# A change to a kernel

A Trainium2 kernel in Tile for eight cores. Each change is traced through the code before it is run; then its result is given, and at the end why.

## The reference

~~~python
import math
import jax, jax.numpy as jnp
from jax import lax
import numpy as np
D_MODEL = 2048
BATCH = 1
SEQ = 1024
DEPTH = 1
CHUNK = 64
HEAD_DIM = 64
N_HEADS = 16
N_KV_HEADS = 2
GROUP = N_HEADS // N_KV_HEADS
ATTN_WIDTH = N_HEADS * HEAD_DIM
KV_WIDTH = N_KV_HEADS * HEAD_DIM
WINDOW = 128
WINDOW_CHUNKS = WINDOW // CHUNK
BAND = WINDOW_CHUNKS * CHUNK
N_BUCKETS = 32
MAX_DISTANCE = 128
CONV_WIDTH = D_MODEL // 2
CONV_K = 3
D_MIX = ATTN_WIDTH + CONV_WIDTH
SPLIT_SIZES = (ATTN_WIDTH, KV_WIDTH, KV_WIDTH, ATTN_WIDTH,
               CONV_WIDTH, CONV_WIDTH, CONV_WIDTH, CONV_WIDTH)
SPLIT_POINTS = tuple(int(s) for s in np.cumsum(SPLIT_SIZES)[:-1])
IN_COLS = int(sum(SPLIT_SIZES))
EPS = 1e-6
NEG = -1e30
kernel_name = "hymba_swa_sink_shortconv_t5bias"
def rmsnorm(x, w):
    xf = x.astype(jnp.float32)
    y = xf * lax.rsqrt(jnp.mean(xf * xf, axis=-1, keepdims=True) + EPS)
    return (y * w.astype(jnp.float32)).astype(x.dtype)
def t5_bucket(rel):
    n = -rel
    half = N_BUCKETS // 2
    ret = (n < 0).astype(np.int32) * half
    n = np.abs(n)
    max_exact = half // 2
    nf = np.maximum(n, 1).astype(np.float32)
    large = max_exact + (np.log(nf / max_exact) / math.log(MAX_DISTANCE / max_exact)
                         * (half - max_exact)).astype(np.int32)
    large = np.minimum(large, half - 1)
    return ret + np.where(n < max_exact, n, large).astype(np.int32)
def band_bias(rel_bias):
    i = np.arange(CHUNK)[:, None]
    j = np.arange(BAND)[None, :]
    rel = j - (WINDOW_CHUNKS - 1) * CHUNK - i
    bucket = jnp.asarray(t5_bucket(rel))
    b = jnp.take(rel_bias.astype(jnp.float32), bucket, axis=0)
    return jnp.transpose(b, (2, 0, 1)).reshape(N_KV_HEADS, GROUP, CHUNK, BAND)
def make_band(t):
    parts = []
    for s in reversed(range(WINDOW_CHUNKS)):
        if s == 0:
            parts.append(t)
        else:
            pad = [(0, 0)] * t.ndim
            pad[1] = (s, 0)
            parts.append(jnp.pad(t, pad)[:, :-s])
    return jnp.concatenate(parts, axis=2)
def swa_sink_attention(q, k, v, sinks, rel_bias):
    b_, s_, _ = q.shape
    nc = s_ // CHUNK
    q = q.reshape(b_, nc, CHUNK, N_KV_HEADS, GROUP, HEAD_DIM)
    kb = make_band(k.reshape(b_, nc, CHUNK, N_KV_HEADS, HEAD_DIM))
    vb = make_band(v.reshape(b_, nc, CHUNK, N_KV_HEADS, HEAD_DIM))
    logits = jnp.einsum('bnqkgd,bnskd->bnkgqs', q, kb).astype(jnp.float32)
    logits = logits * (1.0 / math.sqrt(HEAD_DIM)) + band_bias(rel_bias)[None, None]
    key_back = (WINDOW_CHUNKS - 1) - jnp.arange(BAND) // CHUNK
    valid = jnp.arange(nc)[:, None] >= key_back[None, :]
    logits = jnp.where(valid[None, :, None, None, None, :], logits, NEG)
    sink = sinks.astype(jnp.float32).reshape(1, 1, N_KV_HEADS, GROUP, 1, 1)
    m = jnp.maximum(jnp.max(logits, axis=-1, keepdims=True), sink)
    p = jnp.exp(logits - m)
    denom = jnp.sum(p, axis=-1, keepdims=True) + jnp.exp(sink - m)
    p = (p / denom).astype(vb.dtype)
    o = jnp.einsum('bnkgqs,bnskd->bnqkgd', p, vb)
    return o.reshape(b_, s_, ATTN_WIDTH)
def short_gated_conv(h, c_gate, b_gate, conv_w, conv_b):
    u = c_gate * h
    up = jnp.pad(u, ((0, 0), (CONV_K - 1, 0), (0, 0)))
    s_ = u.shape[1]
    y = conv_b
    for t in range(CONV_K):
        y = y + conv_w[t] * up[:, t:t + s_]
    return b_gate * y
def setup_float32(seed: int = 0) -> dict:
    key = jax.random.key(0)
    ks = jax.random.split(key, 9)
    f32 = jnp.float32
    x = jax.random.normal(ks[0], (BATCH, SEQ, D_MODEL), f32)
    norm_w = 1.0 + 0.02 * jax.random.normal(ks[1], (DEPTH, D_MODEL), f32)
    w_in = jax.random.normal(ks[2], (DEPTH, D_MODEL, IN_COLS), f32) * D_MODEL ** -0.5
    sinks = jax.random.normal(ks[3], (DEPTH, N_HEADS), f32)
    conv_w = jax.random.normal(ks[4], (DEPTH, CONV_K, CONV_WIDTH), f32) * CONV_K ** -0.5
    conv_b = 0.01 * jax.random.normal(ks[5], (DEPTH, CONV_WIDTH), f32)
    w_out = jax.random.normal(ks[6], (DEPTH, D_MIX, D_MODEL), f32) * D_MIX ** -0.5
    rel_bias = 0.5 * jax.random.normal(ks[7], (N_BUCKETS, N_HEADS), f32)
    final_norm_w = 1.0 + 0.02 * jax.random.normal(ks[8], (D_MODEL,), f32)
    return {"x": x, "norm_w": norm_w, "w_in": w_in, "sinks": sinks,
            "conv_w": conv_w, "conv_b": conv_b, "w_out": w_out,
            "rel_bias": rel_bias, "final_norm_w": final_norm_w}
def reference_float32(x, norm_w, w_in, sinks, conv_w, conv_b, w_out, rel_bias, final_norm_w):
    for l in range(DEPTH):
        hn = rmsnorm(x, norm_w[l])
        proj = jnp.einsum('bsd,de->bse', hn, w_in[l])
        q, k, v, g_attn, h, c_gate, b_gate, g_conv = jnp.split(proj, SPLIT_POINTS, axis=-1)
        attn = swa_sink_attention(q, k, v, sinks[l], rel_bias)
        conv = short_gated_conv(h, c_gate, b_gate, conv_w[l], conv_b[l])
        mixed = jnp.concatenate([attn * jax.nn.silu(g_attn),
                                 conv * jax.nn.silu(g_conv)], axis=-1)
        x = x + jnp.einsum('bse,ed->bsd', mixed, w_out[l])
    return rmsnorm(x, final_norm_w)
_drawn_inputs = setup_float32
def setup_float32(seed=0):
    import zlib
    import numpy as np
    out = dict(_drawn_inputs(seed))
    spreads = {}
    factors = {'norm_w': 3.449, 'sinks': 64.0, 'conv_b': 61.587, 'final_norm_w': 8.186, 'rel_bias': 5.706}
    for name, (base, spread) in spreads.items():
        noise = np.random.default_rng([zlib.crc32(name.encode()), seed]).standard_normal(out[name].shape)
        drawn = base * np.exp(spread * noise) if base else spread * noise
        out[name] = __import__('jax').numpy.asarray(drawn.astype(out[name].dtype))
    for name, factor in factors.items():
        out[name] = (out[name] * factor).astype(out[name].dtype)
    return out
def setup_inputs():
    return {k: jnp.asarray(v).astype(jnp.bfloat16) for k, v in setup_float32(0).items()}
def reference(**inputs):
    out = reference_float32(**{k: v.astype(jnp.float32) for k, v in inputs.items()})
    return jax.tree.map(lambda v: v.astype(jnp.bfloat16), out)
~~~

## The kernel

This version passes the check below. Lines that stand in the diff are not repeated here, as marked.

~~~python
import math
import numpy as np
import concourse.bass as bass
# ... lines 4 to 9 stand in the diff
ACTF = mybir.ActivationFunctionType
AX = mybir.AxisListType
D = 2048
KT = 16
HALO = 64
TOK = 512
EPS = 1e-6
NEG8 = -8e30
def input_shard_spec():
    q = ("core_b", "hbm")
    return {
        "w_out": (None, None, q),
        "sinks": (None, q),
        "conv_w": (None, None, q),
        "conv_b": (None, q),
        "rel_bias": (None, q),
        "final_norm_w": (q,),
    }
def _onehot():
    rel = np.arange(192) - 127
    n = -rel
    half, me = 16, 8
    ret = (n < 0).astype(np.int32) * half
    n = np.abs(n)
    nf = np.maximum(n, 1).astype(np.float32)
    large = me + (np.log(nf / me) / math.log(128 / me) * (half - me)).astype(np.int32)
    large = np.minimum(large, half - 1)
    b = ret + np.where(n < me, n, large).astype(np.int32)
# ... lines 38 to 103 stand in the diff
        nc.sync.dma_start(
# ... lines 105 to 236 stand in the diff
            nc.vector.tensor_reduce(mx[:], S[:], axis=AX.X, op=ALU.max)
            mm = wk.tile([128, 2, 2], F32, name="mm")
            nc.vector.scalar_tensor_tensor(
                mm[:], mx[:], 0.125, sinkf[:].unsqueeze(1).to_broadcast([128, 2, 2]), op0=ALU.mult, op1=ALU.max
            )
            nm = wk.tile([128, 2, 2], F32, name="nm")
            nc.vector.tensor_scalar(nm[:], mm[:], -1.0, None, op0=ALU.mult)
# ... lines 244 to 352 stand in the diff
~~~

## The check

Each version is built for the chip and then run in the instruction-level simulator with its race detector on. The run must end, and the outputs must be finite and agree with the reference within bounds. A version can fail by a data race, a semaphore race, a deadlock, NaN or inf, wrong values, a read of memory that it has not written, or a refusal by the build. The simulator fills memory that was never written with NaN and refuses most reads of bytes that still belong to an earlier tile. Tile gives a tile its slot at its first write; tiles of one tag take their slots in the order in which the code first writes them, while other ready work may be reordered; a deadlock over slots is found when the kernel is built.

## Change 1, to the kernel above

~~~diff
--- before.py
+++ after.py
@@ -4,6 +4,8 @@
 import concourse.tile as tile
 from concourse import mybir
 from concourse.masks import make_identity
+from concourse.libnrt import PhysicalAddress, get_dma_mask_from_physical, logical_to_physical_core_id
+from concourse.kernels.custom_comms.operand import DstId, remote_transfer
 BF = mybir.dt.bfloat16
 F32 = mybir.dt.float32
 ALU = mybir.AluOpType
@@ -38,66 +40,171 @@
     e = np.zeros((32, 192), np.float32)
     e[b, np.arange(192)] = 8.0
     return e
+HALF_GROUP = 4
+ENGINES = 16
+def _routes(parity):
+    phys = [logical_to_physical_core_id(lg, parity, trn_type="TRN2") for lg in range(128)]
+    table = {}
+    for lg, ps in enumerate(phys):
+        chip = lg - lg % 8
+        rank = lg % 8
+        first = chip + rank - rank % 4
+        taken, group = 0, []
+        for r in range(first, first + 4):
+            pd = phys[r]
+            free = get_dma_mask_from_physical(ps, pd) & ~taken
+            eng = [e for e in range(ENGINES) if free >> e & 1][:4]
+            assert len(eng) == 4
+            m = sum(1 << e for e in eng)
+            taken |= m
+            group.append((pd, m))
+        root = phys[chip]
+        table[ps] = (rank, group, (root, get_dma_mask_from_physical(ps, root)))
+    return table
 def kernel(tc, ins, outs):
     nc = tc.nc
     x, w_in = ins["x"], ins["w_in"]
     out = outs[0]
-    pid_sp = nc.sync.partition_id()
-    half_sp, cq_sp = pid_sp // 4, pid_sp % 4
-    pid_act = nc.scalar.partition_id()
-    cq_act = pid_act % 4
-    pid_v = nc.vector.partition_id()
-    half_v, cq_v = pid_v // 4, pid_v % 4
+    ET = mybir.EngineType
+    routes = [_routes(0), _routes(1)]
     with (
         tc.sbuf_pool(name="sb", bufs=1) as sb,
         tc.sbuf_pool(name="wk", bufs=2) as wk,
-        tc.sbuf_pool(name="wts", bufs=7) as wts,
         tc.psum_pool(name="ps", bufs=1) as ps,
         tc.tile_pool(name="dr", bufs=1, space=bass.MemoryType.DRAM) as dr,
+        tc.manual_schedule(engines={ET.PE, ET.SP}),
     ):
-        xT = sb.tile([128, KT, HALO + TOK], BF, name="xT")
-        seg = {"q": 0, "kv": 1024, "g": 1280, "h": 2304, "c": 3328, "b": 4352, "gc": 5376}
-        W = {}
-        for n in seg:
-            W[n] = wts.tile([128, KT, 256], BF, tag="w", name="w_" + n)
-        wv = w_in[0].rearrange("(k p) c -> p k c", p=128)
-        def load_w(n, k0, k1):
-            if n == "kv":
-                src = wv[:, k0:k1, 1024:1280]
-            else:
-                src = wv[:, k0:k1, bass.ds(cq_act * 256 + seg[n], 256)]
-            nc.scalar.dma_start(out=W[n][:, k0:k1, :], in_=src)
-        def load_x(k0, k1):
-            nc.sync.dma_start_transpose(
-                out=xT[:, k0:k1, HALO:],
-                in_=x[0][bass.ds(half_sp * 512, 512), 128 * k0 : 128 * k1],
-            )
+        warm = sb.tile([128, 512], BF, name="warm")
+        nc.vector.memset(warm[:], 0.0)
+        wps = ps.tile([128, 512], F32, tag="b7", name="wps")
+        for _ in range(9):
+            nc.tensor.matmul(wps[:], warm[:, 0:128], warm[:], start=True, stop=True)
         params = sb.tile([24, 128], BF, name="params")
         nc.scalar.dma_start(out=params[0:16, :], in_=ins["norm_w"][0].rearrange("(a b) -> a b", a=16))
         nc.scalar.dma_start(out=params[16:22, :], in_=ins["conv_w"][0].rearrange("t (a b) -> (t a) b", a=2))
         nc.scalar.dma_start(out=params[22:24, :], in_=ins["conv_b"][0].rearrange("(a b) -> a b", a=2))
+        pid_sp = nc.sync.partition_id()
+        half_sp, cq_sp = pid_sp // 4, pid_sp % 4
+        pid_v = nc.vector.partition_id()
+        half_v, cq_v = pid_v // 4, pid_v % 4
+        xT = sb.tile([128, KT, HALO + TOK], BF, name="xT")
+        Wkv = sb.tile([128, KT, 256], BF, tag="wA", name="Wkv")
+        Wq = sb.tile([128, KT, 256], BF, tag="wB", name="Wq")
+        Wg = sb.tile([128, KT, 2, 256], BF, tag="wC", name="Wg")
+        Wc = sb.tile([128, KT, 3, 256], BF, name="Wc")
+        wv = w_in[0].rearrange("(k p) c -> p k c", p=128)
+        w5 = w_in[0][:, 1280:6400].rearrange("(k p) (s c) -> p k s c", p=128, s=5)
+        csl = bass.ds(cq_sp * 256, 256)
         ks = [(0, 1), (1, 2), (2, 4), (4, 8), (8, 12), (12, 16)]
-        for k0, k1 in ks:
-            load_x(k0, k1)
-            for n in ("kv", "q", "g", "gc"):
-                load_w(n, k0, k1)
-        nc.sync.dma_start_transpose(
-            out=xT[:, :, 0:HALO], in_=x[0][bass.ds(half_sp * 448, 64), :]
-        )
-        for n in ("h", "c", "b"):
-            for k0, k1 in ((0, 8), (8, 16)):
-                load_w(n, k0, k1)
+        def load_x(k0, k1):
+            nc.sync.dma_start_transpose(
+                out=xT[:, k0:k1, HALO:], in_=x[0][bass.ds(half_sp * 512, 512), 128 * k0 : 128 * k1]
+            )
+        def load_kv(eng, k0, k1):
+            eng.dma_start(out=Wkv[:, k0:k1, :], in_=wv[:, k0:k1, 1024:1280])
+        load_kv(nc.scalar, 0, 2)
         relb = sb.tile([32, 4], BF, name="relb")
-        nc.sync.dma_start(out=relb[:], in_=ins["rel_bias"][:, :])
+        nc.gpsimd.dma_start(out=relb[:], in_=ins["rel_bias"][:, :])
         eh = nc.inline_tensor(_onehot(), name="t5_onehot")
         eh_sb = sb.tile([32, 192], F32, name="eh_sb")
-        nc.sync.dma_start(out=eh_sb[:], in_=eh[:, :])
+        nc.gpsimd.dma_start(out=eh_sb[:], in_=eh[:, :])
         sink = sb.tile([128, 2], BF, name="sink")
         for h in range(2):
             src = ins["sinks"][0].rearrange("(p h) -> h p", h=2)[h : h + 1, :]
-            nc.sync.dma_start(out=sink[64 * h : 64 * h + 64, :], in_=src.to_broadcast([64, 2]))
-        fw = sb.tile([128, 512], BF, name="fw")
-        nc.sync.dma_start(out=fw[:], in_=ins["final_norm_w"].rearrange("(a b) -> a b", a=1).to_broadcast([128, 512]))
+            nc.gpsimd.dma_start(out=sink[64 * h : 64 * h + 64, :], in_=src.to_broadcast([64, 2]))
+        identf = sb.tile([128, 128], F32, name="identf")
+        make_identity(nc, identf[:])
+        ident = sb.tile([128, 128], BF, name="ident")
+        nc.vector.tensor_copy(ident[:], identf[:])
+        ones = sb.tile([128, 2], F32, name="ones")
+        nc.vector.memset(ones[:], 1.0)
+        mhalf = sb.tile([128, 8], F32, name="mhalf")
+        nc.vector.memset(mhalf[:], -0.5)
+        epsb = sb.tile([128, 1], F32, name="epsb")
+        nc.vector.memset(epsb[:], EPS)
+        flags = sb.tile([128, 4], F32, name="flags")
+        nc.vector.memset(flags[:, 0:1], 0.0)
+        nc.vector.memset(flags[:, 1:2], 1.0)
+        nc.vector.memset(flags[:, 2:3], NEG8)
+        nc.vector.memset(flags[:, 3:4], 0.0)
+        keep = sb.tile([128, 1], F32, name="keep")
+        negm = sb.tile([128, 1], F32, name="negm")
+        pT_ps = ps.tile([128, 24], BF, tag="b7", name="pT_ps")
+        nc.tensor.transpose(pT_ps[:], params[:], ident[0:24, 0:24])
+        pT = sb.tile([128, 24], F32, name="pT")
+        nc.vector.tensor_copy(pT[:], pT_ps[:])
+        for gi, (k0, k1) in enumerate(ks):
+            load_x(k0, k1)
+            if k0 >= 2:
+                load_kv(nc.sync, k0, k1)
+            nc.sync.dma_start(out=Wq[:, k0:k1, :], in_=wv[:, k0:k1, csl])
+            if k1 - k0 == 1:
+                nc.sync.dma_start(out=Wg[:, k0, :, :], in_=w5[:, k0, 0:5:4, csl])
+            else:
+                for s in range(2):
+                    nc.sync.dma_start(out=Wg[:, k0:k1, s, :], in_=w5[:, k0:k1, 4 * s, csl])
+            if gi == 3:
+                nc.sync.dma_start_transpose(out=xT[:, :, 0:HALO], in_=x[0][bass.ds(half_sp * 448, 64), :])
+        relf = sb.tile([32, 4], F32, name="relf")
+        nc.vector.tensor_copy(relf[:], relb[:])
+        nc.vector.tensor_copy(keep[:], flags[:, bass.ds(half_v, 1)])
+        nc.vector.tensor_copy(negm[:], flags[:, bass.ds(half_v + 2, 1)])
+        t_sb = sb.tile([4, 192], BF, name="t_sb")
+        xs0 = sb.tile([128, 2, HALO + TOK], BF, name="xs0")
+        xs = [xs0[:, k] if k < 2 else xT[:, k] for k in range(KT)]
+        acc = sb.tile([128, HALO + TOK], F32, name="acc")
+        wkv = sb.tile([128, KT, 2, 64], BF, name="wkv")
+        P1 = [ps.tile([128, TOK], F32, tag=f"b{i}", name=f"p1_{i}") for i in range(7)]
+        def lhs1(i, k):
+            if i == 0:
+                return wkv[:, k, :, :].rearrange("p a b -> p (a b)")
+            j = (i - 1) % 2
+            if i < 3:
+                return Wq[:, k, 128 * j : 128 * j + 128]
+            return Wg[:, k, (i - 3) // 2, 128 * j : 128 * j + 128]
+        def mm1(i, k):
+            nc.tensor.matmul(P1[i][:], lhs1(i, k), xs[k][:, HALO:], start=(k == 0), stop=(k == KT - 1))
+        for k0, k1 in [(0, 2)] + ks[2:]:
+            nc.vector.tensor_copy(
+                wkv[:, k0:k1, :, :],
+                Wkv[:, k0:k1, :].rearrange("p k (s h c) -> p k s h c", s=2, h=2)[:, :, :, bass.ds(cq_v // 2, 1), :].rearrange("p k s o c -> p k s (o c)"),
+            )
+            for k in range(k0, k1):
+                nc.vector.tensor_scalar(xs[k][:, HALO:], xT[:, k, HALO:], pT[:, k : k + 1], None, op0=ALU.mult)
+                sq = wk.tile([128, TOK], F32, tag="w0", name="sq")
+                nc.scalar.activation(sq[:], xT[:, k, HALO:], ACTF.Square)
+                if k == 0:
+                    nc.vector.tensor_copy(acc[:, HALO:], sq[:])
+                else:
+                    nc.vector.tensor_add(acc[:, HALO:], acc[:, HALO:], sq[:])
+                if k < 12:
+                    for i in range(7):
+                        mm1(i, k)
+                if k == 3:
+                    t_ps = ps.tile([4, 192], F32, tag="b7", name="t_ps")
+                    nc.tensor.matmul(t_ps[:], relf[:], eh_sb[:], start=True, stop=True)
+                    nc.vector.tensor_copy(t_sb[:], t_ps[:])
+            if k0 == 8:
+                sqh = sb.tile([128, KT, HALO], F32, name="sqh")
+                nc.scalar.activation(sqh[:], xT[:, :, 0:HALO], ACTF.Square)
+                nc.vector.tensor_tensor(
+                    xs0[:, :, 0:HALO], xT[:, 0:2, 0:HALO], pT[:, 0:2].unsqueeze(2).to_broadcast([128, 2, HALO]), op=ALU.mult
+                )
+                nc.vector.tensor_tensor(
+                    xT[:, 2:, 0:HALO], xT[:, 2:, 0:HALO], pT[:, 2:KT].unsqueeze(2).to_broadcast([128, KT - 2, HALO]), op=ALU.mult
+                )
+                nc.vector.tensor_reduce(acc[:, 0:HALO], sqh[:].rearrange("p k t -> p t k"), axis=AX.X, op=ALU.add)
+        scr = dr.tile([4, 64, 192], BF, name="scr")
+        nc.sync.dma_start(out=scr[:], in_=t_sb[:].unsqueeze(1).to_broadcast([4, 64, 192]))
+        for k0, k1 in ((0, 8), (8, 16)):
+            for s in range(3):
+                nc.sync.dma_start(out=Wc[:, k0:k1, s, :], in_=w5[:, k0:k1, 1 + s, csl])
+        bias = sb.tile([128, 2, 2, 128], BF, name="bias")
+        sf = scr[:].rearrange("h i u -> h (i u)")
+        for p in range(2):
+            for h in range(2):
+                src = sf[2 * p + h : 2 * p + h + 1, 63 : 63 + 64 * 191].rearrange("o (i u) -> (o i) u", u=191)[:, 0:128]
+                nc.sync.dma_start(out=bias[64 * h : 64 * h + 64, 0, p, :], in_=src)
         wo = sb.tile([128, KT, 512], BF, name="wo")
         nc.sync.dma_start(out=wo[:], in_=ins["w_out"][0].rearrange("(k p) c -> p k c", p=128))
         xres = sb.tile([128, 4, 512], BF, name="xres")
@@ -105,132 +212,79 @@
             out=xres[:],
             in_=x[0][bass.ds(half_sp * 512, 512), bass.ds(cq_sp * 512, 512)].rearrange("(t p) c -> p t c", p=128),
         )
-        ident = sb.tile([128, 128], BF, name="ident")
-        make_identity(nc, ident[:])
-        ones = sb.tile([128, 128], F32, name="ones")
-        nc.vector.memset(ones[:], 1.0)
-        flags = sb.tile([128, 4], F32, name="flags")
-        nc.vector.memset(flags[:, 0:1], 0.0)
-        nc.vector.memset(flags[:, 1:2], 1.0)
-        nc.vector.memset(flags[:, 2:3], NEG8)
-        nc.vector.memset(flags[:, 3:4], 0.0)
-        keep = sb.tile([128, 1], F32, name="keep")
-        nc.vector.tensor_copy(keep[:], flags[:, bass.ds(half_v, 1)])
-        negm = sb.tile([128, 1], F32, name="negm")
-        nc.vector.tensor_copy(negm[:], flags[:, bass.ds(half_v + 2, 1)])
-        mhalf = sb.tile([128, 8], F32, name="mhalf")
-        nc.vector.memset(mhalf[:], -0.5)
-        epsb = sb.tile([128, 1], F32, name="epsb")
-        nc.vector.memset(epsb[:], EPS)
-        pT_ps = ps.tile([128, 24], BF, tag="b7", name="pT_ps")
-        nc.tensor.transpose(pT_ps[:], params[:], ident[0:24, 0:24])
-        pT = sb.tile([128, 24], F32, name="pT")
-        nc.vector.tensor_copy(pT[:], pT_ps[:])
-        relf = sb.tile([32, 4], F32, name="relf")
-        nc.vector.tensor_copy(relf[:], relb[:])
-        t_ps = ps.tile([4, 192], F32, tag="b7", name="t_ps")
-        nc.tensor.matmul(t_ps[:], relf[:], eh_sb[:], start=True, stop=True)
-        t_sb = sb.tile([4, 192], BF, name="t_sb")
-        nc.vector.tensor_copy(t_sb[:], t_ps[:])
-        scr = dr.tile([4, 64, 192], BF, name="scr")
-        nc.sync.dma_start(out=scr[:], in_=t_sb[:].unsqueeze(1).to_broadcast([4, 64, 192]))
-        bias = sb.tile([128, 2, 2, 128], BF, name="bias")
-        sf = scr[:].rearrange("h i u -> h (i u)")
-        for p in range(2):
-            for h in range(2):
-                src = sf[2 * p + h : 2 * p + h + 1, 63 : 63 + 64 * 191].rearrange("o (i u) -> (o i) u", u=191)[:, 0:128]
-                nc.sync.dma_start(out=bias[64 * h : 64 * h + 64, 0, p, :], in_=src)
+        fw = sb.tile([128, 512], BF, name="fw")
+        nc.sync.dma_start(out=fw[:], in_=ins["final_norm_w"].rearrange("(a b) -> a b", a=1).to_broadcast([128, 512]))
         nc.vector.tensor_copy(bias[:, 1, :, :], bias[:, 0, :, :])
         bias0 = sb.tile([128, 2, 2, 128], BF, name="bias0")
         nc.vector.tensor_copy(bias0[:], bias[:])
-        nc.vector.tensor_scalar(
-            bias0[:, 0, :, 0:64], bias[:, 0, :, 0:64], negm[:], None, op0=ALU.add
-        )
-        xs = xT
-        acc = sb.tile([128, HALO + TOK], F32, name="acc")
-        wkv = sb.tile([128, KT, 2, 64], BF, name="wkv")
-        blocks1 = [("kv", 0), ("q", 0), ("q", 1), ("g", 0), ("g", 1), ("gc", 0), ("gc", 1)]
-        P1 = [ps.tile([128, TOK], F32, tag=f"b{i}", name=f"p1_{i}") for i in range(7)]
-        for k0, k1 in ks:
-            nc.vector.tensor_copy(
-                wkv[:, k0:k1, :, :],
-                W["kv"][:, k0:k1, :].rearrange("p k (s h c) -> p k s h c", s=2, h=2)[:, :, :, bass.ds(cq_v // 2, 1), :].rearrange("p k s o c -> p k s (o c)"),
-            )
+        nc.vector.tensor_scalar(bias0[:, 0, :, 0:64], bias[:, 0, :, 0:64], negm[:], None, op0=ALU.add)
+        sinkf = sb.tile([128, 2], F32, name="sinkf")
+        nc.vector.tensor_copy(sinkf[:], sink[:])
+        st = ps.tile([128, 8], F32, tag="b7", name="st")
+        blk = [HALO, HALO + 128, HALO + 256, HALO + 384, 0]
+        for j, b in enumerate(blk):
+            nc.tensor.matmul(st[:, j : j + 1], acc[:, b : b + 128], ones[:, 0:1], start=True, stop=True, skip_group_check=True)
+        r = sb.tile([128, 5], F32, name="r")
+        nc.vector.tensor_scalar(r[:], st[:, 0:5], 1.0 / D, EPS, op0=ALU.mult, op1=ALU.add)
+        nc.gpsimd.tensor_tensor(r[:], r[:], mhalf[:, 0:5], op=ALU.pow)
+        for i in (0, 1):
+            for k in range(12, KT):
+                mm1(i, k)
+        RB = sb.tile([128, HALO + TOK], F32, name="RB")
+        RBp = ps.tile([128, TOK], F32, tag="b7", name="RBp")
+        for j in range(4):
+            nc.tensor.matmul(RBp[:, 128 * j : 128 * j + 128], r[:, j : j + 1].to_broadcast([128, 128]), identf[:], start=True, stop=True, skip_group_check=True)
+        nc.scalar.copy(RB[:, HALO:], RBp[:])
+        for k in range(12, KT):
+            mm1(2, k)
+        hb = ps.tile([128, 2, HALO], F32, tag="b7", name="hb")
+        nc.tensor.matmul(hb[:, 0, :], r[:, 4:5].to_broadcast([128, 128]), identf[:, 0:HALO], start=True, stop=True, skip_group_check=True)
         for k in range(KT):
-            sq = wk.tile([128, TOK], F32, name="sq")
-            nc.scalar.activation(sq[:], xT[:, k, HALO:], ACTF.Square)
-            nc.vector.tensor_scalar(
-                xs[:, k, HALO:], xT[:, k, HALO:], pT[:, k : k + 1], None, op0=ALU.mult
-            )
-            if k == 0:
-                nc.vector.tensor_copy(acc[:, HALO:], sq[:])
-            else:
-                nc.vector.tensor_add(acc[:, HALO:], acc[:, HALO:], sq[:])
-            for i, (n, j) in enumerate(blocks1):
-                lhs = wkv[:, k, :, :].rearrange("p a b -> p (a b)") if n == "kv" else W[n][:, k, 128 * j : 128 * j + 128]
-                nc.tensor.matmul(P1[i][:], lhs, xs[:, k, HALO:], start=(k == 0), stop=(k == KT - 1))
-        sqh = sb.tile([128, KT, HALO], F32, name="sqh")
-        nc.scalar.activation(sqh[:], xT[:, :, 0:HALO], ACTF.Square)
-        nc.vector.tensor_tensor(
-            xs[:, :, 0:HALO], xT[:, :, 0:HALO], pT[:, 0:KT].unsqueeze(2).to_broadcast([128, KT, HALO]), op=ALU.mult
-        )
-        nc.vector.tensor_reduce(acc[:, 0:HALO], sqh[:].rearrange("p k t -> p t k"), axis=AX.X, op=ALU.add)
-        RB = sb.tile([128, HALO + TOK], F32, name="RB")
-        for a, b in ((HALO, HALO + TOK), (0, HALO)):
-            st = ps.tile([128, b - a], F32, tag="b7", name="st")
-            nc.tensor.matmul(st[:], ones[:], acc[:, a:b], start=True, stop=True)
-            nc.scalar.activation(RB[:, a:b], st[:], ACTF.Sqrt, scale=1.0 / D, bias=epsb[:])
-        nc.vector.reciprocal(RB[:], RB[:])
-        RB2 = sb.tile([128, HALO + TOK], F32, name="RB2")
-        nc.vector.tensor_mul(RB2[:], RB[:], RB[:])
-        kvh = ps.tile([128, HALO], F32, tag="b7", name="kvh")
-        for k in range(KT):
-            nc.tensor.matmul(kvh[:], wkv[:, k, :, :].rearrange("p a b -> p (a b)"), xs[:, k, 0:HALO], start=(k == 0), stop=(k == KT - 1))
+            nc.tensor.matmul(hb[:, 1, :], lhs1(0, k), xs[k][:, 0:HALO], start=(k == 0), stop=(k == KT - 1), skip_group_check=True)
+        nc.scalar.copy(RB[:, 0:HALO], hb[:, 0, :])
+        for i in (3, 4, 5, 6):
+            for k in range(12, KT):
+                mm1(i, k)
         kvT = sb.tile([128, HALO + TOK], BF, name="kvT")
+        kT2 = sb.tile([128, HALO + TOK], BF, name="kT2")
         nc.vector.tensor_mul(kvT[:, HALO:], P1[0][:], RB[:, HALO:])
-        nc.vector.tensor_mul(kvT[:, 0:HALO], kvh[:], RB[:, 0:HALO])
-        kT2 = sb.tile([128, HALO + TOK], BF, name="kT2")
-        nc.scalar.copy(kT2[0:64, :], kvT[0:64, :])
-        nc.scalar.copy(kT2[64:128, :], kvT[0:64, :])
-        qT, sg, sgc = [], [], []
+        qT = []
         for p in range(2):
             t = sb.tile([128, TOK], BF, name=f"qT{p}")
             nc.vector.tensor_mul(t[:], P1[1 + p][:], RB[:, HALO:])
             qT.append(t)
-        def silu_half2(dst, src_ps):
-            gs = wk.tile([128, TOK], F32, name="gs")
-            nc.vector.tensor_mul(gs[:], src_ps[:], RB[:, HALO:])
-            th = wk.tile([128, TOK], F32, name="th")
+        nc.vector.tensor_mul(kvT[:, 0:HALO], hb[:, 1, :], RB[:, 0:HALO])
+        nc.scalar.copy(kT2[64:128, :], kvT[0:64, :])
+        sg = []
+        gst = []
+        for i in range(4):
+            gs = wk.tile([128, TOK], F32, tag=f"gs{i % 2}", name="gs")
+            nc.vector.tensor_mul(gs[:], P1[3 + i][:], RB[:, HALO:])
+            th = wk.tile([128, TOK], F32, tag="w2", name="th")
             nc.scalar.activation(th[:], gs[:], ACTF.Tanh, scale=0.5)
-            nc.vector.scalar_tensor_tensor(dst[:], th[:], 1.0, gs[:], op0=ALU.add, op1=ALU.mult)
-        for p in range(2):
-            t = sb.tile([128, TOK], F32, name=f"sg{p}")
-            silu_half2(t, P1[3 + p])
+            t = sb.tile([128, TOK], BF, name=f"sg{i}")
             sg.append(t)
-        for p in range(2):
-            t = sb.tile([128, TOK], F32, name=f"sgc{p}")
-            silu_half2(t, P1[5 + p])
-            sgc.append(t)
-        mine = sb.tile([128, 2, 4, 256], BF, name="mine")
+            gst.append((gs, th))
+        RB2 = sb.tile([128, HALO + TOK], F32, name="RB2")
         vt_ps = ps.tile([128, 8, 128], BF, tag="b0", name="vt_ps")
         for n in range(8):
             nc.tensor.transpose(vt_ps[:, n, :], kvT[:, 64 * n : 64 * n + 128], ident[:])
         v_sb = sb.tile([128, 8, 64], BF, name="v_sb")
-        nc.vector.tensor_copy(v_sb[:], vt_ps[:, :, 64:128])
-        sinkf = sb.tile([128, 2], F32, name="sinkf")
-        nc.vector.tensor_copy(sinkf[:], sink[:])
+        nc.scalar.copy(v_sb[:], vt_ps[:, :, 64:128])
         PT = sb.tile([128, 16, 128], BF, name="PT")
-        for s in range(4):
-            S = ps.tile([128, 2, 2, 128], F32, tag="b1", name="S")
+        Pns = {}
+        def scores(s, bank):
+            S = ps.tile([128, 2, 2, 128], F32, tag=bank, name="S")
             bt = bias0 if s == 0 else bias
             nc.tensor.matmul(S[:], ident[:], bt[:], start=True, stop=False, skip_group_check=True)
             for c in range(2):
                 n = 2 * s + c
                 for p in range(2):
                     for h in range(2):
-                        r = slice(64 * h, 64 * h + 64)
+                        r_ = slice(64 * h, 64 * h + 64)
+                        kt = kvT if h == 0 else kT2
                         nc.tensor.matmul(
-                            S[r, c, p, :], qT[p][r, 64 * n : 64 * n + 64], kT2[r, 64 * n : 64 * n + 128],
+                            S[r_, c, p, :], qT[p][r_, 64 * n : 64 * n + 64], kt[r_, 64 * n : 64 * n + 128],
                             start=False, stop=True, skip_group_check=True,
                         )
             mx = wk.tile([128, 2, 2], F32, name="mx")
@@ -244,109 +298,181 @@
             sd = wk.tile([128, 2, 2], F32, name="sd")
             nc.vector.tensor_tensor(sd[:], sinkf[:].unsqueeze(1).to_broadcast([128, 2, 2]), mm[:], op=ALU.subtract)
             es = wk.tile([128, 2, 2], F32, name="es")
-            nc.scalar.activation(es[:], sd[:], ACTF.Exp)
             den = wk.tile([128, 2, 2], F32, name="den")
-            E = wk.tile([128, 2, 2, 128], F32, name="E")
+            E = wk.tile([128, 2, 2, 128], F32, tag="w0", name="E")
             for c in range(2):
                 for p in range(2):
                     nc.scalar.activation(
                         E[:, c, p, :], S[:, c, p, :], ACTF.Exp, scale=0.125,
                         bias=nm[:, c, p : p + 1], accum_out=den[:, c, p : p + 1],
                     )
+            nc.scalar.activation(es[:], sd[:], ACTF.Exp)
             nc.vector.tensor_add(den[:], den[:], es[:])
             nc.vector.reciprocal(den[:], den[:])
             Pn = wk.tile([128, 2, 2, 128], BF, name="Pn")
-            nc.vector.tensor_tensor(
-                Pn[:], E[:], den[:].unsqueeze(3).to_broadcast([128, 2, 2, 128]), op=ALU.mult
-            )
-            pt_ps = ps.tile([128, 4, 128], BF, tag="b2", name="pt_ps")
+            nc.vector.tensor_tensor(Pn[:], E[:], den[:].unsqueeze(3).to_broadcast([128, 2, 2, 128]), op=ALU.mult)
+            Pns[s] = Pn
+        def transp(s, bank):
+            pt_ps = ps.tile([128, 4, 128], BF, tag=bank, name="pt_ps")
             for i in range(4):
-                nc.tensor.transpose(pt_ps[:, i, :], Pn[:, i // 2, i % 2, :], ident[:])
+                nc.tensor.transpose(pt_ps[:, i, :], Pns[s][:, i // 2, i % 2, :], ident[:])
             nc.scalar.copy(PT[:, 4 * s : 4 * s + 4, :], pt_ps[:])
-        for p in range(2):
-            O = ps.tile([128, TOK], F32, tag=f"b{3+p}", name=f"O{p}")
+        m_at = sb.tile([128, 2, TOK], BF, name="m_at")
+        m_cA = sb.tile([128, 2, 256], BF, name="m_cA")
+        m_cB = [sb.tile([128, 256], BF, name=f"m_cB{j}") for j in range(2)]
+        def gate(i):
+            gs, th = gst[i]
+            nc.vector.scalar_tensor_tensor(sg[i][:], th[:], 1.0, gs[:], op0=ALU.add, op1=ALU.mult)
+        def values(p, bank):
+            O = ps.tile([128, TOK], F32, tag=bank, name=f"O{p}")
             for n in range(8):
                 for h in range(2):
                     nc.tensor.matmul(
                         O[64 * h : 64 * h + 64, 64 * n : 64 * n + 64], v_sb[:, n, :], PT[:, 2 * n + p, 64 * h : 64 * h + 64],
                         start=True, stop=True, skip_group_check=True,
                     )
-            nc.vector.scalar_tensor_tensor(
-                mine[:, :, p, :], O[:].rearrange("q (t c) -> q t c", t=2), 0.5, sg[p][:].rearrange("q (t c) -> q t c", t=2),
-                op0=ALU.mult, op1=ALU.mult,
-            )
+            nc.vector.scalar_tensor_tensor(m_at[:, p, :], O[:], 0.5, sg[p][:], op0=ALU.mult, op1=ALU.mult)
         u = [sb.tile([128, 2 + TOK], F32, name=f"u{j}") for j in range(2)]
-        for part in range(2):
+        def conv(part, j, banks, dst):
             t0 = HALO + 256 * part
             lo = t0 - 2 if part == 0 else t0
             nt = 258 if part == 0 else 256
-            for j in range(2):
-                hp = ps.tile([128, 258], F32, tag=f"b{5}", name="hp")
-                cp = ps.tile([128, 258], F32, tag=f"b{6}", name="cp")
-                bp = ps.tile([128, 256], F32, tag=f"b{7}", name="bp")
+            hp = ps.tile([128, 258], F32, tag=banks[0], name="hp")
+            cp = ps.tile([128, 258], F32, tag=banks[1], name="cp")
+            bp = ps.tile([128, 256], F32, tag=banks[2], name="bp")
+            for i, (t, a, n) in enumerate(((hp, lo, nt), (cp, lo, nt), (bp, t0, 256))):
                 for k in range(KT):
-                    nc.tensor.matmul(hp[:, 0:nt], W["h"][:, k, 128 * j : 128 * j + 128], xs[:, k, lo : lo + nt], start=(k == 0), stop=(k == KT - 1))
-                for k in range(KT):
-                    nc.tensor.matmul(cp[:, 0:nt], W["c"][:, k, 128 * j : 128 * j + 128], xs[:, k, lo : lo + nt], start=(k == 0), stop=(k == KT - 1))
-                for k in range(KT):
-                    nc.tensor.matmul(bp[:], W["b"][:, k, 128 * j : 128 * j + 128], xs[:, k, t0 : t0 + 256], start=(k == 0), stop=(k == KT - 1))
-                o = lo - HALO + 2
-                hs = wk.tile([128, 258], F32, name="hs")
-                nc.vector.tensor_mul(hs[:, 0:nt], hp[:, 0:nt], RB2[:, lo : lo + nt])
-                nc.vector.tensor_mul(u[j][:, o : o + nt], hs[:, 0:nt], cp[:, 0:nt])
-                if part == 0:
-                    nc.vector.tensor_scalar(u[j][:, 0:2], u[j][:, 0:2], keep[:], None, op0=ALU.mult)
-                b0 = 256 * part
-                cw = lambda t: pT[:, 16 + 2 * t + j : 17 + 2 * t + j]
-                y = wk.tile([128, 256], F32, name="y")
-                nc.scalar.activation(y[:], u[j][:, b0 : b0 + 256], ACTF.Identity, scale=cw(0), bias=pT[:, 22 + j : 23 + j])
-                nc.vector.scalar_tensor_tensor(y[:], u[j][:, b0 + 1 : b0 + 257], cw(1), y[:], op0=ALU.mult, op1=ALU.add)
-                nc.vector.scalar_tensor_tensor(y[:], u[j][:, b0 + 2 : b0 + 258], cw(2), y[:], op0=ALU.mult, op1=ALU.add)
-                bs = wk.tile([128, 256], F32, name="bs")
-                nc.vector.tensor_mul(bs[:], bp[:], RB[:, t0 : t0 + 256])
-                z = wk.tile([128, 256], F32, name="z")
-                nc.gpsimd.tensor_tensor(z[:], y[:], sgc[j][:, b0 : b0 + 256], op=ALU.mult)
-                nc.vector.scalar_tensor_tensor(mine[:, part, 2 + j, :], bs[:], 0.5, z[:], op0=ALU.mult, op1=ALU.mult)
-        rg = [list(range(8))]
-        rec = [wts.tile([128, 8, 2, 256], BF, tag="w", name=f"rec{t}") for t in range(4)]
-        with tc.collective(replica_groups=rg, shared_outs=[r[:] for r in rec], sems=4) as cc:
-            for n, (t, kind) in enumerate(((0, 0), (1, 0), (0, 1), (1, 1))):
-                i = cc.remote_dma_broadcast_einops(rec[2 * t + kind][:], mine[:, t, 2 * kind : 2 * kind + 2], remote_sem=cc.sems[n], repeat="R p f c -> S p R f c")
-                cc.wait_inc(cc.sems[n], i, acquire=[rec[2 * t + kind][:]])
+                    nc.tensor.matmul(t[:, 0:n], Wc[:, k, i, 128 * j : 128 * j + 128], xs[k][:, a : a + n], start=(k == 0), stop=(k == KT - 1))
+            o = lo - HALO + 2
+            hs = wk.tile([128, 258], F32, name="hs")
+            nc.vector.tensor_mul(hs[:, 0:nt], hp[:, 0:nt], RB2[:, lo : lo + nt])
+            nc.vector.tensor_mul(u[j][:, o : o + nt], hs[:, 0:nt], cp[:, 0:nt])
+            if part == 0:
+                nc.vector.tensor_scalar(u[j][:, 0:2], u[j][:, 0:2], keep[:], None, op0=ALU.mult)
+            b0 = 256 * part
+            cw = lambda t: pT[:, 16 + 2 * t + j : 17 + 2 * t + j]
+            y = wk.tile([128, 256], F32, name="y")
+            nc.scalar.activation(y[:], u[j][:, b0 : b0 + 256], ACTF.Identity, scale=cw(0), bias=pT[:, 22 + j : 23 + j])
+            nc.vector.scalar_tensor_tensor(y[:], u[j][:, b0 + 1 : b0 + 257], cw(1), y[:], op0=ALU.mult, op1=ALU.add)
+            nc.vector.scalar_tensor_tensor(y[:], u[j][:, b0 + 2 : b0 + 258], cw(2), y[:], op0=ALU.mult, op1=ALU.add)
+            z = wk.tile([128, 256], F32, name="z")
+            nc.vector.tensor_mul(z[:], RB[:, t0 : t0 + 256], sg[2 + j][:, b0 : b0 + 256])
+            nc.vector.scalar_tensor_tensor(z[:], y[:], 0.5, z[:], op0=ALU.mult, op1=ALU.mult)
+            nc.vector.tensor_mul(dst, bp[:], z[:])
+        scores(0, "b1")
+        scores(1, "b7")
+        gate(0)
+        gate(1)
+        nc.vector.tensor_mul(RB2[:], RB[:], RB[:])
+        gate(2)
+        conv(0, 0, ("b2", "b3", "b4"), m_cA[:, 0, :])
+        transp(0, "b0")
+        transp(1, "b1")
+        scores(2, "b7")
+        scores(3, "b0")
+        gate(3)
+        conv(0, 1, ("b5", "b6", "b1"), m_cA[:, 1, :])
+        transp(2, "b7")
+        transp(3, "b0")
+        values(0, "b1")
+        values(1, "b7")
+        r_at = sb.tile([128, 4, 2, TOK], BF, name="r_at")
+        r_cA = sb.tile([128, 4, 2, 256], BF, name="r_cA")
+        r_cB = [sb.tile([128, 4, 256], BF, name=f"r_cB{j}") for j in range(2)]
+        yr = [
+            sb.tile([128, 8, 516], BF, tag="wA", name="yr0"),
+            sb.tile([128, 8, 516], BF, tag="wB", name="yr1"),
+        ]
+        yr23 = sb.tile([128, 2, 8, 516], BF, tag="wC", name="yr23")
+        nc.gpsimd.memset(yr[0][:], 0.0)
+        nc.gpsimd.memset(yr[1][:], 0.0)
+        nc.gpsimd.memset(yr23[:], 0.0)
+        yv = [yr[0][:], yr[1][:], yr23[:, 0], yr23[:, 1]]
         ysend = sb.tile([128, 4, 516], BF, name="ysend")
-        for t in range(2):
-            mixc = []
-            for kind in range(2):
-                m = wk.tile([128, 4, 2, 256], BF, name="mixc")
-                nc.vector.tensor_copy(m[:].rearrange("p a b c -> p (a b c)"), rec[2 * t + kind][:].rearrange("p (h a) b c -> p h (a b c)", h=2)[:, bass.ds(half_v, 1), :].rearrange("p o f -> p (o f)"))
-                mixc.append(m)
-            for tb in range(2):
-                T = 2 * t + tb
-                op = ps.tile([128, 512], F32, tag=f"b{T}", name=f"op{T}")
+        with tc.collective(
+            replica_groups=[list(range(8))],
+            shared_outs=[r_at[:], r_cA[:], r_cB[0][:], r_cB[1][:], yr[0][:], yr[1][:], yr23[:]],
+            sems=9,
+        ) as cc:
+            def group_send(pieces):
+                for arm in tc.SwitchCoreId([ET.Pool], n=256):
+                    rank, group, _ = routes[arm.node_id_4 & 1][arm.pa.phys]
+                    for s, src, dst in pieces:
+                        transfers = []
+                        for pd, m in group:
+                            pa = PhysicalAddress.from_phys(pd)
+                            transfers.append(remote_transfer(
+                                dst_ids=[DstId(rid=pa.rid, pnc=pa.pnc)], dma_engine_mask=m,
+                                remote_sem=cc.sems[s].sem, src=src, dst=dst[:, rank % 4],
+                            ))
+                        cc.remote_dma_fused(transfers)
+                for s, src, dst in pieces:
+                    cc.wait_inc(cc.sems[s], ENGINES, acquire=[dst])
+            def root_send(pieces):
+                for arm in tc.SwitchCoreId([ET.Pool], n=256):
+                    table = routes[arm.node_id_4 & 1]
+                    rank, _, (pd, m) = table[arm.pa.phys]
+                    pa = PhysicalAddress.from_phys(pd)
+                    for s, src, dst in pieces:
+                        cc.remote_dma_fused([remote_transfer(
+                            dst_ids=[DstId(rid=pa.rid, pnc=pa.pnc)], dma_engine_mask=m,
+                            remote_sem=cc.sems[s].sem, src=src, dst=dst[:, rank],
+                        )])
+                        if rank == 0:
+                            got = sum(bin(v[2][1]).count("1") for v in table.values() if v[2][0] == pd)
+                            cc.wait_inc(cc.sems[s], got, acquire=[dst])
+            conv(1, 0, ("b2", "b3", "b4"), m_cB[0][:])
+            conv(1, 1, ("b5", "b6", "b0"), m_cB[1][:])
+            group_send([(0, m_at[:], r_at[:]), (1, m_cA[:], r_cA[:]), (2, m_cB[0][:], r_cB[0][:]), (3, m_cB[1][:], r_cB[1][:])])
+            def lhs2(kk, T):
+                t0 = 128 * T
+                if kk < 8:
+                    return r_at[:, kk // 2, kk % 2, t0 : t0 + 128]
+                a, j = (kk - 8) % 4, (kk - 8) // 4
+                if T < 2:
+                    return r_cA[:, a, j, t0 : t0 + 128]
+                return r_cB[j][:, a, t0 - 256 : t0 - 128]
+            def wrow(kk):
+                if kk < 8:
+                    return kk
+                return 8 + 2 * ((kk - 8) % 4) + (kk - 8) // 4
+            def proj(T, c0, c1, bank):
+                n = c1 - c0
+                op = ps.tile([128, 512], F32, tag=bank, name=f"op{T}")
                 for kk in range(KT):
-                    kind, a, f = kk // 8, kk % 8 // 2, kk % 2
-                    nc.tensor.matmul(op[:], mixc[kind][:, a, f, 128 * tb : 128 * tb + 128], wo[:, kk, :], start=(kk == 0), stop=(kk == KT - 1))
-                yf = wk.tile([128, 512], F32, name="yf")
-                nc.vector.tensor_add(yf[:], op[:], xres[:, T, :])
-                junk = wk.tile([128, 512], F32, name="junk")
+                    nc.tensor.matmul(op[:, 0:n], lhs2(kk, T), wo[:, wrow(kk), c0:c1], start=(kk == 0), stop=(kk == KT - 1))
+                yf = wk.tile([128, 512], F32, tag="gs0", name="yf")
+                nc.vector.tensor_add(yf[:, 0:n], op[:, 0:n], xres[:, T, c0:c1])
+                junk = wk.tile([128, 512], F32, tag="w2", name="junk")
                 ss = wk.tile([128, 1], F32, name="ss")
-                nc.scalar.activation(junk[:], yf[:], ACTF.Square, accum_out=ss[:])
-                nc.gpsimd.tensor_tensor(ysend[:, T, 0:512], yf[:], fw[:], op=ALU.mult)
+                nc.scalar.activation(junk[:, 0:n], yf[:, 0:n], ACTF.Square, accum_out=ss[:])
+                nc.vector.tensor_mul(ysend[:, T, c0:c1], yf[:, 0:n], fw[:, c0:c1])
+                return ss
+            def sums(T, ss):
                 nc.vector.tensor_copy(ysend[:, T, 512:513], ss[:])
                 nc.vector.tensor_tensor(ysend[:, T, 513:514], ss[:], ysend[:, T, 512:513], op=ALU.subtract)
-                nc.vector.memset(ysend[:, T, 514:516], 0.0)
-        yr = [wts.tile([128, 8, 516], BF, tag="w", name=f"yr{T}") for T in range(4)]
-        with tc.collective(replica_groups=rg, shared_outs=[r[:] for r in yr], sems=4) as cc:
-            for T in range(4):
-                i = cc.remote_dma_broadcast_einops(yr[T][:], ysend[:, T], remote_sem=cc.sems[T], repeat="R p c -> S p R c")
-                cc.wait_inc(cc.sems[T], i, acquire=[yr[T][:]])
-        for T in range(4):
-            sst = wk.tile([128, 2], F32, name="sst")
-            nc.vector.tensor_reduce(sst[:], yr[T][:, :, 512:514].rearrange("p (h a) o -> p h a o", h=2), axis=AX.XY, op=ALU.add)
-            nc.vector.tensor_scalar(sst[:], sst[:], 1.0 / D, EPS, op0=ALU.mult, op1=ALU.add)
-            rs = wk.tile([128, 2], F32, name="rs")
-            nc.gpsimd.tensor_tensor(rs[:], sst[:], mhalf[:, 0:2], op=ALU.pow)
-            for h in range(2):
-                o = wk.tile([128, 4, 512], BF, name="o")
-                nc.vector.tensor_scalar(o[:], yr[T][:, 4 * h : 4 * h + 4, 0:512], rs[:, h : h + 1], None, op0=ALU.mult)
-                nc.sync.dma_start(out=out[0][512 * h + 128 * T : 512 * h + 128 * T + 128, :].rearrange("p (a c) -> p a c", a=4), in_=o[:])
+            def final(T):
+                sst = wk.tile([128, 2], F32, name="sst")
+                nc.vector.tensor_reduce(sst[:], yv[T][:, :, 512:514].rearrange("p (h a) o -> p h a o", h=2), axis=AX.XY, op=ALU.add)
+                rs = wk.tile([128, 2], F32, name="rs")
+                nc.scalar.activation(rs[:], sst[:], ACTF.Sqrt, scale=1.0 / D, bias=epsb[:])
+                nc.vector.reciprocal(rs[:], rs[:])
+                for h in range(2):
+                    o = wk.tile([128, 4, 512], BF, name="o")
+                    nc.vector.tensor_scalar(o[:], yv[T][:, 4 * h : 4 * h + 4, 0:512], rs[:, h : h + 1], None, op0=ALU.mult)
+                    nc.sync.dma_start(out=out[0][512 * h + 128 * T : 512 * h + 128 * T + 128, :].rearrange("p (a c) -> p a c", a=4), in_=o[:])
+            nc.gpsimd.memset(ysend[:, :, 512:516], 0.0)
+            sums(0, proj(0, 0, 512, "b1"))
+            sums(1, proj(1, 0, 512, "b7"))
+            root_send([(4, ysend[:, 0], yv[0]), (5, ysend[:, 1], yv[1])])
+            sums(2, proj(2, 0, 512, "b2"))
+            final(0)
+            root_send([(6, ysend[:, 2], yv[2])])
+            sa = proj(3, 0, 256, "b3")
+            final(1)
+            sb_ = proj(3, 256, 512, "b4")
+            nc.vector.tensor_add(sb_[:], sa[:], sb_[:])
+            sums(3, sb_)
+            root_send([(7, ysend[:, 3, 0:256], yv[3][:, :, 0:256]), (8, ysend[:, 3, 256:516], yv[3][:, :, 256:516])])
+            final(2)
+            final(3)
~~~

### Trace

1. Hunks in the diff's order.
- Imports: remote-transfer helpers.
- `_routes`: per-core tables of (rank, four group destinations with engine masks, root with mask).
- Context: `wts` removed, `tc.manual_schedule(engines={ET.PE, ET.SP})` added.
- Prologue: nine warm matmuls into `b7`; weights become `Wkv` (tag `wA`), `Wq` (`wB`), `Wg` (`wC`) and `Wc`; small loads move to the Pool queue.
- Phase 1: new `xs0`, list `xs`, new order of scale and square, halo part inside `k0 == 8`.
- Statistics: `st` columns, `r`, `RBp`, `hb` in `b7`.
- Attention and convolution split into functions with bank arguments; `th` on tag `w2`, `sq` and `E` on `w0`.
- Communication: one collective, nine semaphores, `group_send` and `root_send`; `yr` reuses `wA`, `wB`, `wC`.
- Projection and `final` rewritten.

2. Weight indices. `w5` covers columns 1280:6400 in five groups of 1024: g, h, c, b, gc. `Wg` takes `0:5:4` or `4 * s`, which are g and gc. `Wc` takes `1 + s`, which are h, c, b. `lhs1` maps i = 1, 2 to Wq halves, 3, 4 to g and 5, 6 to gc. These agree with the old `blocks1`.

3. SP order, now fixed. `scr` is stored from `t_sb`, which needs the matmul placed at k == 3. That matmul follows k = 0..3 on PE, whose loads (gi 0..2) stand ahead of `scr` on SP. Nothing before `scr` waits for anything behind it. No cycle here.

4. PE order and bank tags. `b7` runs wps, pT_ps, t_ps, st, RBp, hb, S(1), S(2), pt(2), O1, op1. Is any predecessor's reader placed behind a PE instruction that itself waits for the bank?
- `pT_ps` is copied by `pT`, `t_ps` by `t_sb`, `st` by `r`, `RBp` and `hb` by scalar copies and the `kvT` halo product. None needs later PE work.
- `b0` runs P1[0], vt_ps, pt(0), S(3), pt(3), then bp of `conv(1, 1)`; `b1` runs P1[1], S(0), pt(1), bp, O0, op0.
- `scores(2)` and `scores(3)` need Pn slots 0 and 1 freed by `transp(0)` and `transp(1)`, which precede them on PE.

That closes.

5. `th` has tag `w2` with two slots, and four are written before any `gate`. The third Tanh needs `gate(0)`, which reads only `th` 0 and `gs` 0. ACT and DVE are not in the manual set, so `gate(0)` can run while that Tanh waits. The `gs` tiles have two slots on each of `gs0` and `gs1`, four in all. No cycle.

6. Phase 1, run by hand. `xs = [xs0[:, k] if k < 2 else xT[:, k] for k in range(KT)]`. The body of the loop is:
`nc.vector.tensor_scalar(xs[k][:, HALO:], xT[:, k, HALO:], pT[:, k : k + 1], None, op0=ALU.mult)` and then
`nc.scalar.activation(sq[:], xT[:, k, HALO:], ACTF.Square)`.
- k = 0 and 1: the product goes to `xs0`; the square reads untouched x.
- k = 2: the product is written to `xT[:, 2, HALO:]`, in place. The square then reads those same bytes. Tile records this as a read after a write, so the square takes x times norm_w.
- k = 15: the same.

The removed code stood the other way round: the Square came first, then the in-place `tensor_scalar`. Does anything restore raw x between the two? `load_x` writes each k once, earlier. Could the scheduler move the Square ahead of the product? The traced dependency is write then read on identical bytes, so no.

7. Size of the error. norm_w is 3.449 times about 1, so its square is about 11.9. The right sum has 2048 terms of x². The kernel's sum for a main token is about (256 + 1792 × 11.9) = 21,600 against 2048, a ratio near 10.5. `r` is the power -0.5 of the mean, so it is too small by about 3.25.

8. The halo is handled differently: `sqh` squares `xT[:, :, 0:HALO]` before the second of the two `tensor_tensor` products writes into it, so r for the halo is right. The first chunk's band on the second half therefore mixes keys of two scales.

9. Consequence. `RB` scales q, k, v, both gates and b, and `RB2` scales h·c. The logits shrink by about 10.5 and v by 3.25. The product of b, h and c, before the bias and the gate, shrinks by about 34. The final norm acts on x + mixed·w_out and x is not scaled, so the error does not cancel. The values stay finite and lie far off.

10. Remaining statistics. `st` column j holds the sums of 128 tokens; block 4 begins at column 0 and only `identf[:, 0:HALO]` of it is used. `RBp` is r broadcast against the identity, giving r[j] on every partition. `hb[:, 1, :]` starts with start=True after `hb[:, 0, :]` in the same bank; the Trainium skill's PSUM page says that this clears bits and not data, so slice 0 survives.

11. `kT2[0:64]` is never written now. The reads use `kt = kvT if h == 0 else kT2` on rows 64:128 for h = 1, which `nc.scalar.copy(kT2[64:128, :], kvT[0:64, :])` writes. Closed.

12. Group sends. Each of four senders uses four engines for each destination; `wait_inc(..., ENGINES)` expects 16 = 4 × 4. Each piece has its own semaphore 0..3. The root sums the mask bits of every sender whose root is itself, on semaphores 4..8, each used once. `wrow` gives 8 + 2a + j for the convolution rows, matching `r_cA[:, a, j]`. Counts agree.

13. Non-root cores. Their `yr` tiles are zeroed by Pool memsets before the collective, so `final` reads written bytes and Sqrt sees EPS rather than NaN. `ysend[:, :, 512:516]` is zeroed before `sums`. Only rank 0 holds the full result; which core's output is compared is not printed. How the collective orders the peers' memsets against arriving writes is not printed either.

14. Space. The large tiles (`xT` 18,432, `Wc` 24,576, `wA` to `wC` about 33,000, `wo` 16,384, `r_*` 16,384 bytes) and the rest stay well under the 208 KiB usable per partition.

15. Weighing. The square of already weighted x for k = 2..15 is certain on every schedule, because the dependency tracker enforces it. No cycle was found in PE or SP order, and no unwritten read. The unseen collective behaviour leaves a smaller chance of a race or a refusal first. The forecast is finite outputs that disagree with the reference, since the main tokens' RMS factor is off by about 3.25.

Verdict before the run: it gives wrong values (chance of passing: 3 in 100).

### Result

The version gave wrong values.

~~~text
AssertionError: relative error 1.042460e+00 > 2e-2
assert 1.0424600517596212 < 0.02
~~~

## Trying a fix

Step 6 already found this fault. The weighted products for k = 2..15 overwrite `xT` before `Square` reads it, so `r` comes out about 3.25 too small. That brings the relative error of 1.042460e+00 against 2e-2. The halo's order is already right.

~~~diff
--- before.py
+++ after.py
@@ -171,7 +171,7 @@
             )
             for k in range(k0, k1):
-                nc.vector.tensor_scalar(xs[k][:, HALO:], xT[:, k, HALO:], pT[:, k : k + 1], None, op0=ALU.mult)
                 sq = wk.tile([128, TOK], F32, tag="w0", name="sq")
                 nc.scalar.activation(sq[:], xT[:, k, HALO:], ACTF.Square)
+                nc.vector.tensor_scalar(xs[k][:, HALO:], xT[:, k, HALO:], pT[:, k : k + 1], None, op0=ALU.mult)
                 if k == 0:
                     nc.vector.tensor_copy(acc[:, HALO:], sq[:])
~~~

With `Square` traced first, the in-place product becomes a write after a read, so every sum takes raw x. The two `w0` slots are still freed by the additions into `acc`, which need no later product, so no cycle arises. Space and semaphore counts are unchanged. The weight indices, halo, gates and root sums agree on recounting. What remains is a second fault in the collective that the wrong values hid, and it weighs little. Chance of passing: 91 in 100.

The patched version passed the check.

The pass confirms that the order of product and `Square` alone separated the wrong values from right ones; the patched version was not run on a chip. The patch cures the fault and keeps the rest of the change. It gives up only a product that may start before its `Square` for k = 2..15, which an in-place write cannot have.

## Why change 1 failed

The deciding rule comes from the code: the sum of squares must read x before the in-place product replaces it. For accesses that conflict, Tile keeps whichever order the code writes, so it preserves a wrong order as faithfully as a right one. Before the change `xs = xT` made the product in place for all k, and the `Square` written above it protected the raw values. A chip would be harmed too, because the program orders the two accesses this way on any machine.

The trace in hindsight. The forecast was right. Step 6 decided it, and the arithmetic of step 7 recounts. Step 9 says too much of the logits: only the product of query and key shrinks by about 10.5, by about 3.25 against the halo keys, while the bias that `ident` puts into `S` and the sink keep their size. The result settles the doubt in step 15 about a race or a refusal coming first: the failing version built, ran to its end and gave finite values. The patched version leaves the sends, the counts and the `yr` memsets as they were and passed, so steps 12 and 13 met no complaint from the check. Which core's output is compared, and how the memsets are ordered against the peers' writes, still rest on code that is not printed.

To carry over. When a change swaps the order of two instructions and a list gives a buffer a second name, work out for which indices the write is in place, and check that every reader of the raw values still precedes it.
